# A change to a kernel

A Trainium2 kernel in Tile. Each change is traced through the code before it is run; then its result is given, and at the end why.

## The reference

~~~python
import jax, jax.numpy as jnp
from jax import lax
import numpy as np
D_MODEL = 1024
BATCH = 1
SEQ = 1024
DEPTH = 1
CHUNK = 64
MIX_WIDTH = D_MODEL
CONV_WIDTH = MIX_WIDTH // 2
RET_WIDTH = MIX_WIDTH - CONV_WIDTH
RET_HEADS = 4
RET_HEAD_DIM = RET_WIDTH // RET_HEADS
CONV_KERNEL = 31
D_FF = 4 * D_MODEL
ROPE_BASE = 10000.0
EPS = 1e-6
IN_WIDTH = 2 * CONV_WIDTH + 4 * RET_WIDTH
kernel_name = "hybrid_conv_retention_encoder"
def rms_norm(x, g):
    xf = x.astype(jnp.float32)
    y = xf * lax.rsqrt(jnp.mean(xf * xf, axis=-1, keepdims=True) + EPS)
    return (y * g.astype(jnp.float32)).astype(x.dtype)
def layer_norm(x, g, b):
    xf = x.astype(jnp.float32)
    mu = jnp.mean(xf, axis=-1, keepdims=True)
    var = jnp.mean(jnp.square(xf - mu), axis=-1, keepdims=True)
    y = (xf - mu) * lax.rsqrt(var + EPS)
    return (y * g.astype(jnp.float32) + b.astype(jnp.float32)).astype(x.dtype)
def conv_group(u, w_dw, b_dw, ln_g, ln_b):
    a, gate = jnp.split(u, 2, axis=-1)
    h = a * jax.nn.sigmoid(gate)
    h = lax.conv_general_dilated(
        h, w_dw[:, None, :], window_strides=(1,),
        padding=[(CONV_KERNEL - 1, 0)],
        dimension_numbers=("NWC", "WIO", "NWC"),
        feature_group_count=CONV_WIDTH) + b_dw
    h = layer_norm(h, ln_g, ln_b)
    return jax.nn.silu(h)
def rotary(x, cos, sin):
    x1, x2 = jnp.split(x, 2, axis=-1)
    c = cos[None, :, None, :]
    s = sin[None, :, None, :]
    return jnp.concatenate([x1 * c - x2 * s, x1 * s + x2 * c], axis=-1)
def chunk_retention(q, k, v):
    b, s, h, d = q.shape
    n = s // CHUNK
    dt = q.dtype
    q = q.reshape(b, n, CHUNK, h, d)
    k = k.reshape(b, n, CHUNK, h, d)
    v = v.reshape(b, n, CHUNK, h, d)
    log_gamma = jnp.log(1.0 - jnp.exp2(-5.0 - jnp.arange(h, dtype=jnp.float32)))
    idx = jnp.arange(CHUNK, dtype=jnp.float32)
    dist = jnp.abs(idx[:, None] - idx[None, :])
    d_intra = jnp.exp(log_gamma[:, None, None] * dist[None]).astype(dt)
    w_key = jnp.exp(log_gamma[:, None] * (CHUNK - 1 - idx)[None]).astype(dt)
    w_qry = jnp.exp(log_gamma[:, None] * (idx + 1.0)[None]).astype(dt)
    g_chunk = jnp.exp(log_gamma * CHUNK).astype(dt)[None, :, None, None]
    scores = jnp.einsum("bnihd,bnjhd->bnhij", q, k) * d_intra
    o_intra = jnp.einsum("bnhij,bnjhe->bnihe", scores, v)
    kv = jnp.einsum("bnjhd,hj,bnjhe->nbhde", k, w_key, v)
    def step(state, kv_c):
        return state * g_chunk + kv_c, state
    _, s_prev = lax.scan(step, jnp.zeros((b, h, d, d), dt), kv)
    o_inter = jnp.einsum("bnihd,hi,nbhde->bnihe", q, w_qry, s_prev)
    return (o_intra + o_inter).reshape(b, s, h, d)
def retention_group(q, k, v, g, norm_g, cos, sin):
    b, s, _ = q.shape
    q = rotary(q.reshape(b, s, RET_HEADS, RET_HEAD_DIM), cos, sin)
    k = rotary(k.reshape(b, s, RET_HEADS, RET_HEAD_DIM), cos, sin) * (RET_HEAD_DIM ** -0.5)
    v = v.reshape(b, s, RET_HEADS, RET_HEAD_DIM)
    o = chunk_retention(q, k, v)
    o = rms_norm(o, norm_g.reshape(RET_HEADS, RET_HEAD_DIM))
    return o.reshape(b, s, RET_WIDTH) * jax.nn.silu(g)
def setup_inputs(seed: int = 0) -> dict:
    key = jax.random.key(seed)
    ks = jax.random.split(key, 16)
    f32 = jnp.float32
    nrm = lambda k, shape, scale: jax.random.normal(k, shape, f32) * scale
    return {
        "x": nrm(ks[0], (BATCH, SEQ, D_MODEL), 1.0),
        "norm1_g": 1.0 + nrm(ks[1], (DEPTH, D_MODEL), 0.02),
        "w_in": nrm(ks[2], (DEPTH, D_MODEL, IN_WIDTH), D_MODEL ** -0.5),
        "conv_w": nrm(ks[3], (DEPTH, CONV_KERNEL, CONV_WIDTH), CONV_KERNEL ** -0.5),
        "conv_b": nrm(ks[4], (DEPTH, CONV_WIDTH), 0.02),
        "conv_ln_g": 1.0 + nrm(ks[5], (DEPTH, CONV_WIDTH), 0.02),
        "conv_ln_b": nrm(ks[6], (DEPTH, CONV_WIDTH), 0.02),
        "ret_norm_g": 1.0 + nrm(ks[7], (DEPTH, RET_WIDTH), 0.02),
        "w_out": nrm(ks[8], (DEPTH, MIX_WIDTH, D_MODEL), MIX_WIDTH ** -0.5),
        "norm2_g": 1.0 + nrm(ks[9], (DEPTH, D_MODEL), 0.02),
        "w_ff1": nrm(ks[10], (DEPTH, D_MODEL, D_FF), D_MODEL ** -0.5),
        "w_ff2": nrm(ks[11], (DEPTH, D_FF, D_MODEL), D_FF ** -0.5),
        "final_g": 1.0 + nrm(ks[12], (D_MODEL,), 0.02),
    }
def reference(x, norm1_g, w_in, conv_w, conv_b, conv_ln_g, conv_ln_b, ret_norm_g,
              w_out, norm2_g, w_ff1, w_ff2, final_g):
    s = x.shape[1]
    pos = jnp.arange(s, dtype=jnp.float32)
    inv_freq = ROPE_BASE ** (-jnp.arange(0, RET_HEAD_DIM, 2, dtype=jnp.float32) / RET_HEAD_DIM)
    ang = pos[:, None] * inv_freq[None, :]
    cos = jnp.cos(ang).astype(x.dtype)
    sin = jnp.sin(ang).astype(x.dtype)
    split_at = [2 * CONV_WIDTH + i * RET_WIDTH for i in range(4)]
    for l in range(DEPTH):
        h = rms_norm(x, norm1_g[l])
        u = h @ w_in[l]
        u_conv, q, k, v, g = jnp.split(u, split_at, axis=-1)
        a_out = conv_group(u_conv, conv_w[l], conv_b[l], conv_ln_g[l], conv_ln_b[l])
        b_out = retention_group(q, k, v, g, ret_norm_g[l], cos, sin)
        x = x + jnp.concatenate([a_out, b_out], axis=-1) @ w_out[l]
        h = rms_norm(x, norm2_g[l])
        x = x + jnp.square(jax.nn.relu(h @ w_ff1[l])) @ w_ff2[l]
    return rms_norm(x, final_g)
_first_inputs = setup_inputs
def setup_inputs(seed=0):
    import zlib
    import numpy as np
    out = dict(_first_inputs(seed))
    spreads = {}
    factors = {'norm1_g': 2.859,
     'conv_b': 15.958,
     'conv_ln_g': 46.488,
     'conv_ln_b': 52.475,
     'ret_norm_g': 20.415,
     'norm2_g': 10.484,
     'final_g': 8.263}
    for name, (base, spread) in spreads.items():
        noise = np.random.default_rng([zlib.crc32(name.encode()), seed]).standard_normal(out[name].shape)
        drawn = base * np.exp(spread * noise) if base else spread * noise
        out[name] = __import__('jax').numpy.asarray(drawn.astype(out[name].dtype))
    for name, factor in factors.items():
        out[name] = (out[name] * factor).astype(out[name].dtype)
    return out
_narrow_inputs = setup_inputs
def setup_inputs(seed=0):
    out = dict(_narrow_inputs(seed))
    wider = {'conv_ln_g': 4.18, 'conv_ln_b': 3.82, 'ret_norm_g': 3.73, 'final_g': 3.23}
    for name, times in wider.items():
        mean = out[name].mean()
        out[name] = (mean + times * (out[name] - mean)).astype(out[name].dtype)
    return out
_drawn_inputs = setup_inputs
def setup_inputs(seed=0):
    import zlib
    import numpy as np
    out = dict(_drawn_inputs(seed))
    spreads = {}
    factors = {}
    for name, (base, spread) in spreads.items():
        noise = np.random.default_rng([zlib.crc32(name.encode()), seed]).standard_normal(out[name].shape)
        drawn = base * np.exp(spread * noise) if base else spread * noise
        out[name] = __import__('jax').numpy.asarray(drawn.astype(out[name].dtype))
    for name, factor in factors.items():
        out[name] = (out[name] * factor).astype(out[name].dtype)
    return out
~~~

## The kernel

This version passes the check below.

~~~python
from contextlib import ExitStack, contextmanager
import concourse.bass as bass
import concourse.tile as tile
from concourse import mybir
from concourse.masks import make_identity
from concourse._compat import with_exitstack
F32 = mybir.dt.float32
F32R = mybir.dt.float32r
BF16 = mybir.dt.bfloat16
AF = mybir.ActivationFunctionType
ALU = mybir.AluOpType
PSUM = bass.MemoryType.PSUM
P = 128
D = 1024
S = 1024
CW = 512
H = 4
KT = 31
PAD = KT - 1
CHUNK = 64
FF = 4096
EPS = 1e-6
ND = D // P
NB = S // P
NC = CW // P
NF = FF // P
HALF = 512
GB = 2
NG = NB // GB
@with_exitstack
def hybrid_layer_kernel(
    ctx: ExitStack,
    tc: tile.TileContext,
    x: bass.AP,
    x_cols: bass.AP,
    w_in: bass.AP,
    w_out: bass.AP,
    w1: bass.AP,
    w2: bass.AP,
    vecs: bass.AP,
    final_g: bass.AP,
    trig: bass.AP,
    decay: bass.AP,
    out: bass.AP,
):
    nc = tc.nc
    pool = lambda name, bufs, **kw: ctx.enter_context(tc.tile_pool(name=name, bufs=bufs, **kw))
    const = pool("const", 1)
    blkp = pool("blkp", NB)
    wp = pool("wp", 13)
    rawp = pool("rawp", 2)
    cp = pool("cp", 7)
    sp = pool("sp", 11)
    tiny = pool("tiny", 8)
    ps = pool("ps", 4, space=PSUM)
    pr = pool("pr", 4, space=PSUM)
    @contextmanager
    def background():
        kept = tc.cur_priority
        tc.cur_priority = kept + 1_000_000
        yield
        tc.cur_priority = kept
    ident = const.tile([P, P], F32, name="ident")
    make_identity(nc, ident)
    mhalf = const.tile([P, H], F32, name="mhalf")
    nc.gpsimd.memset(mhalf, -0.5)
    eps1 = const.tile([P, 1], F32, name="eps1")
    nc.gpsimd.memset(eps1, EPS)
    minus1 = const.tile([P, 1], F32, name="minus1")
    nc.gpsimd.memset(minus1, -1.0)
    NV = vecs.shape[1]
    vec = const.tile([P, NV], F32, name="vec")
    o = 0
    cols = {}
    for nm, n in (("n1", ND), ("n2", ND), ("lg", NC), ("lb", NC), ("rg", NC), ("cb", NC), ("cw", NC * KT)):
        cols[nm] = o
        o += n
    col = lambda nm, i: vec[:, cols[nm] + i : cols[nm] + i + 1]
    trg = const.tile([P, 2, NB, 64], F32, name="trg")
    dec = const.tile([P, H * P + 2 * H], F32, name="dec")
    mask = dec[:, 0 : H * P].rearrange("p (h t) -> p h t", h=H)
    vdec = dec[:, H * P : H * P + H]
    oeps = dec[:, H * P + H : H * P + 2 * H]
    gblk = [(1.0 - 2.0 ** (-5 - h)) ** P for h in range(H)]
    ordered = {mybir.EngineType.PE, mybir.EngineType.Activation, mybir.EngineType.DVE}
    def load_raw(src, spare=False):
        if spare:
            raw = cp.tile(list(src.shape), F32, tag="c", name="raw")
        else:
            raw = rawp.tile(list(src.shape), F32, tag="raw", name="raw")
        nc.sync.dma_start(raw, src)
        return raw
    def split(raw, scales, on_dve=False):
        w = wp.tile([P, 2] + list(raw.shape[1:]), F32R, tag="w", name="w")
        if scales is None:
            nc.scalar.activation(w[:, 0], raw, AF.Copy)
            nc.vector.tensor_tensor(w[:, 1], raw, w[:, 0].bitcast(F32), ALU.subtract)
        else:
            for i, s in enumerate(scales):
                if on_dve:
                    nc.vector.tensor_scalar(w[:, 0, i], raw[:, i], s, None, ALU.mult)
                else:
                    nc.scalar.activation(w[:, 0, i], raw[:, i], AF.Copy, scale=s)
                nc.vector.scalar_tensor_tensor(
                    w[:, 1, i], raw[:, i], s, w[:, 0, i].bitcast(F32), ALU.mult, ALU.subtract
                )
        return w
    def load_split(src, scales):
        return split(load_raw(src), scales)
    def mm3(acc, lh, ll, rh, rl, first, last):
        nc.tensor.matmul(acc, lhsT=lh, rhs=rh, start=first, stop=False)
        nc.tensor.matmul(acc, lhsT=lh, rhs=rl, start=False, stop=False)
        nc.tensor.matmul(acc, lhsT=ll, rhs=rh, start=False, stop=last)
    def rstd_of(var, scale, n=1):
        m = tiny.tile([P, H], F32, tag="m", name="m")
        nc.gpsimd.tensor_scalar(m[:, :n], var, scale, EPS, ALU.mult, ALU.add)
        r = tiny.tile([P, H], F32, tag="r", name="r")
        nc.gpsimd.tensor_tensor(r[:, :n], m[:, :n], mhalf[:, :n], ALU.pow)
        return r
    def mean_sq(src):
        tr = sp.tile([P, D], BF16, tag="s", name="trash")
        ss = tiny.tile([P, 1], F32, tag="ss1", name="ss")
        nc.scalar.activation(tr, src, AF.Square, scale=D**-0.5, accum_out=ss)
        return ss
    class Columns:
        def __init__(self):
            self.tiles = {}
        def new(self, h):
            for g in range(2):
                for k in range(2):
                    self.tiles[h, g, k] = wp.tile([P, 4, HALF], F32R, tag="w", name="cols")
        def quad(self, g, k, t):
            return self.tiles[t // 4, g, k][:, :, (t % 4) * P : (t % 4 + 1) * P]
        def block(self, d, k, t):
            return self.quad(d // 4, k, t)[:, d % 4]
        def half(self, d, k, h):
            return self.tiles[h, d // 4, k][:, d % 4]
    def columns_of(src, dst, t):
        if t % 4 == 0:
            dst.new(t // 4)
        for g in range(2):
            pt = pr.tile([P, 4, P], F32, tag="r", name="pt")
            for i in range(4):
                d = 4 * g + i
                nc.tensor.transpose(out=pt[:, i], in_=src[:, d * P : (d + 1) * P], identity=ident)
            split_evac(pt, dst.quad(g, 0, t), dst.quad(g, 1, t))
    def split_evac(src, hi, lo):
        nc.scalar.activation(hi, src, AF.Copy)
        nc.vector.tensor_tensor(lo, src, hi.bitcast(F32), ALU.subtract)
    blk = [blkp.tile([P, 2, CW], F32, tag="blk", name=f"blk{b}") for b in range(NB)]
    flat = lambda b: blk[b].rearrange("p n e -> p (n e)")
    hT = Columns()
    n1_of = lambda i: [col("n1", 2 * i), col("n1", 2 * i + 1)]
    def chunk_w(c):
        return [load_split(w_in[c, i], n1_of(i)) for i in range(ND // 2)]
    def proj_tokens(w, b, acc, d, first, last):
        lh = hT.block(d, 0, b)
        ll = hT.block(d, 1, b)
        mm3(acc, lh, ll, w[d // 2][:, 0, d % 2], w[d // 2][:, 1, d % 2], first, last)
    def bank(i):
        if i % 2:
            return pr.tile([P, HALF], F32, tag="r", name="acc")
        return ps.tile([P, HALF], F32, tag="mm", name="acc")
    def proj_group(w, blocks, i=0):
        accs = [bank(i) for _ in blocks]
        for d in range(ND):
            for a, b in zip(accs, blocks):
                proj_tokens(w, b, a, d, d == 0, d == ND - 1)
        return accs
    r1 = {}
    def evac_v(b, acc):
        nc.vector.scalar_tensor_tensor(
            blk[b][:, 0].rearrange("p (h e) -> p h e", h=H),
            acc.rearrange("p (h e) -> p h e", h=H),
            r1[b],
            vdec.unsqueeze(2).broadcast_to([P, H, P]),
            ALU.mult,
            ALU.mult,
        )
    def load_cols(t, parts=1):
        raw = cp.tile([P, ND, P], F32, tag="c", name="xcol")
        n = ND // parts
        for i in range(parts):
            nc.sync.dma_start(raw[:, i * n : (i + 1) * n], x_cols[t, :, i * n : (i + 1) * n])
        return raw
    def split_cols(raw, t):
        if t % 4 == 0:
            hT.new(t // 4)
        for g in range(2):
            split_evac(raw[:, 4 * g : 4 * g + 4], hT.quad(g, 0, t), hT.quad(g, 1, t))
    def stats(t):
        xt = cp.tile([P, D], F32, tag="c", name="xt")
        nc.sync.dma_start(xt, x[t * P : (t + 1) * P, :])
        r1[t] = const.tile([P, 1], F32, name=f"r1_{t}")
        m = tiny.tile([P, 1], F32, tag="nmr", name="m1")
        nc.gpsimd.tensor_tensor(m, mean_sq(xt), eps1, ALU.add)
        nc.gpsimd.tensor_tensor(r1[t], m, mhalf[:, 0:1], ALU.pow)
    raws = [rawp.tile([P, 2, CW], F32, tag="raw", name="raw")]
    xc = [cp.tile([P, ND, P], F32, tag="c", name="xcol")]
    nc.sync.dma_start(xc[0][:, 0:4], x_cols[0, :, 0:4])
    nc.sync.dma_start(vec, vecs)
    nc.sync.dma_start(raws[0][:, 0], w_in[0, 0][:, 0])
    nc.sync.dma_start(raws[0][:, 1], w_in[0, 0][:, 1])
    nc.sync.dma_start(xc[0][:, 4:8], x_cols[0, :, 4:8])
    raws.append(load_raw(w_in[0, 1]))
    raws += [load_raw(w_in[0, i], spare=True) for i in range(2, 4)]
    xc.append(load_cols(1))
    nc.sync.dma_start(dec, decay)
    with tc.manual_schedule(engines=ordered):
        split_cols(xc[0], 0)
        wv = [split(raws[i], n1_of(i)) for i in range(ND // 2)]
        acc0 = bank(0)
        for d in range(ND):
            proj_tokens(wv, 0, acc0, d, d == 0, d == ND - 1)
        split_cols(xc[1], 1)
    stats(0)
    for t in range(1, 4):
        if t > 1:
            split_cols(xc[t], t)
        xc.append(load_cols(t + 1))
        stats(t)
        acc = bank(0)
        for d in range(ND):
            proj_tokens(wv, t, acc, d, d == 0, d == ND - 1)
        evac_v(t - 1, acc0)
        acc0 = acc
    evac_v(3, acc0)
    for t in range(4, NB):
        if t > 4:
            xc.append(load_cols(t))
        split_cols(xc[t], t)
        stats(t)
    for b, acc in zip(range(4, 8), proj_group(wv, range(4, 8))):
        evac_v(b, acc)
    nc.sync.dma_start(trg, trig)
    ones = const.tile([P, P], F32, name="ones")
    nc.gpsimd.memset(ones, 1.0)
    r1_row = []
    for h in range(2):
        pb = pr.tile([P, 4, P], F32, tag="r", name="pb")
        for i in range(4):
            diag = sp.tile([P, P], F32, tag="s", name="diag")
            nc.gpsimd.tensor_scalar(diag, ident, r1[4 * h + i], None, ALU.mult)
            nc.tensor.matmul(pb[:, i], lhsT=ones, rhs=diag, start=True, stop=True)
        row = sp.tile([P, HALF], F32, tag="s", name="row")
        nc.scalar.activation(row, pb.rearrange("p i t -> p (i t)"), AF.Copy)
        r1_row.append(row)
    glu = []
    wc = [chunk_w(1)]
    for c in range(2):
        w = wc[c]
        for j in range(2):
            if j == 1:
                if c == 0:
                    wc.append(chunk_w(2))
                else:
                    wk = chunk_w(3)
            accs = [bank(j) for _ in range(4)]
            for d in range(ND):
                for q in range(2):
                    lo = (2 * j + q) * P
                    for h in range(2):
                        mm3(
                            accs[2 * q + h],
                            w[d // 2][:, 0, d % 2, lo : lo + P],
                            w[d // 2][:, 1, d % 2, lo : lo + P],
                            hT.half(d, 0, h),
                            hT.half(d, 1, h),
                            d == 0,
                            d == ND - 1,
                        )
            g = cp.tile([P, PAD + S], F32, tag="c", name="glu")
            nc.gpsimd.memset(g[:, 0:PAD], 0.0)
            for h in range(2):
                zg = sp.tile([P, HALF], F32, tag="s", name="zg")
                nc.vector.tensor_tensor(zg, accs[2 + h], r1_row[h], ALU.mult)
                sg = sp.tile([P, HALF], F32, tag="s", name="sg")
                nc.scalar.activation(sg, zg, AF.Sigmoid)
                sr = sp.tile([P, HALF], F32, tag="s", name="sr")
                nc.gpsimd.tensor_tensor(sr, sg, r1_row[h], ALU.mult)
                nc.vector.tensor_tensor(
                    g[:, PAD + h * HALF : PAD + (h + 1) * HALF], accs[h], sr, ALU.mult
                )
            glu.append(g)
    ys = []
    with background():
        for c in range(NC):
            y = cp.tile([P, S], F32, tag="c", name="y")
            tap = lambda k: col("cw", c * KT + k)
            nc.vector.tensor_scalar(y, glu[c][:, 0:S], tap(0), col("cb", c), ALU.mult, ALU.add)
            for k in range(1, KT):
                nc.vector.scalar_tensor_tensor(y, glu[c][:, k : k + S], tap(k), y, ALU.mult, ALU.add)
            ys.append(y)
    def rotary(b, acc, dst):
        a4 = acc.rearrange("p (h k f) -> p h k f", h=H, k=2)
        t1 = sp.tile([P, CW], F32, tag="s", name="t1")
        t2 = sp.tile([P, H, 2, 64], F32, tag="s", name="t2")
        cos = trg[:, 0, b].unsqueeze(1).broadcast_to([P, 2 * H, 64])
        sin = trg[:, 1, b].unsqueeze(1).broadcast_to([P, H, 64])
        nc.vector.scalar_tensor_tensor(
            t1.rearrange("p (k f) -> p k f", f=64), acc.rearrange("p (k f) -> p k f", f=64), r1[b], cos, ALU.mult, ALU.mult
        )
        for k in range(2):
            nc.vector.scalar_tensor_tensor(t2[:, :, k], a4[:, :, 1 - k], r1[b], sin, ALU.mult, ALU.mult)
        t14 = t1.rearrange("p (h k f) -> p h k f", h=H, k=2)
        d4 = dst.rearrange("p (h k f) -> p h k f", h=H, k=2)
        nc.vector.tensor_tensor(d4[:, :, 0], t14[:, :, 0], t2[:, :, 0], ALU.subtract)
        nc.vector.tensor_tensor(d4[:, :, 1], t14[:, :, 1], t2[:, :, 1], ALU.add)
    w = wk
    for g in range(2):
        if g == 1:
            wq = chunk_w(4)
        for b, acc in zip(range(4 * g, 4 * g + 4), proj_group(w, range(4 * g, 4 * g + 4), g)):
            rotary(b, acc, blk[b][:, 1])
    state = [None]
    def rotated(b, acc):
        qr = sp.tile([P, CW], F32, tag="s", name="qr")
        rotary(b, acc, qr)
        return qr
    def retention(b, qr):
        v = blk[b][:, 0].rearrange("p (h e) -> p h e", h=H)
        k = blk[b][:, 1].rearrange("p (h e) -> p h e", h=H)
        pk = pr.tile([P, H, P], F32, tag="r", name="pk")
        for h in range(H):
            nc.tensor.transpose(out=pk[:, h], in_=k[:, h], identity=ident)
        kT = sp.tile([P, H, P], F32, tag="s", name="kT")
        nc.scalar.activation(kT, pk, AF.Copy)
        pq = pr.tile([P, H, P], F32, tag="r", name="pq")
        for h in range(H):
            nc.tensor.transpose(out=pq[:, h], in_=qr[:, h * P : (h + 1) * P], identity=ident)
        qT = sp.tile([P, H, P], F32, tag="s", name="qT")
        nc.scalar.activation(qT, pq, AF.Copy)
        psc = pr.tile([P, H, P], F32, tag="r", name="psc")
        for h in range(H):
            nc.tensor.matmul(psc[:, h], lhsT=kT[:, h], rhs=qT[:, h], start=True, stop=True)
        sT = sp.tile([P, H, P], F32, tag="s", name="sT")
        nc.vector.tensor_tensor(sT, psc, mask, ALU.mult)
        po = pr.tile([P, H, P], F32, tag="r", name="po")
        for h in range(H):
            nc.tensor.matmul(po[:, h], lhsT=sT[:, h], rhs=v[:, h], start=True, stop=state[0] is None)
            if state[0] is not None:
                nc.tensor.matmul(po[:, h], lhsT=qT[:, h], rhs=state[0][:, h], start=False, stop=True)
        if b < NB - 1:
            pkv = pr.tile([P, H, P], F32, tag="r", name="pkv")
            for h in range(H):
                nc.tensor.matmul(pkv[:, h], lhsT=k[:, h], rhs=v[:, h], start=True, stop=True)
            new = sp.tile([P, H, P], F32, tag="s", name="state")
            if state[0] is None:
                nc.scalar.activation(new, pkv, AF.Copy)
            else:
                for h in range(H):
                    nc.vector.scalar_tensor_tensor(
                        new[:, h], state[0][:, h], gblk[h], pkv[:, h], ALU.mult, ALU.add
                    )
            state[0] = new
        ss = tiny.tile([P, H], F32, tag="ss", name="sso")
        tr = sp.tile([P, H, P], BF16, tag="s", name="trash")
        for h in range(H):
            nc.scalar.activation(tr[:, h], po[:, h], AF.Square, scale=P**-0.5, accum_out=ss[:, h : h + 1])
        m = tiny.tile([P, H], F32, tag="m", name="mo")
        nc.gpsimd.tensor_tensor(m, ss, oeps, ALU.add)
        r = tiny.tile([P, H], F32, tag="r", name="ro")
        nc.gpsimd.tensor_tensor(r, m, mhalf, ALU.pow)
        for h in range(H):
            nc.scalar.activation(v[:, h], po[:, h], AF.Copy, scale=r[:, h : h + 1])
    waiting = []
    for g in range(NG):
        if g == NG - 1:
            wg = chunk_w(5)
        blocks = range(GB * g, GB * g + GB)
        accs = proj_group(wq, blocks)
        for b, qr in waiting:
            retention(b, qr)
        waiting = [(b, rotated(b, acc)) for b, acc in zip(blocks, accs)]
    def load_wo(first, scales):
        return [
            load_split(w_out[first + c].unsqueeze(1), [col("rg", c)] if scales else None) for c in range(NC)
        ]
    for g in range(NG):
        if g == NG - 1:
            wo = load_wo(NC, True)
        blocks = range(GB * g, GB * g + GB)
        accs = proj_group(wg, blocks)
        for b, qr in waiting:
            retention(b, qr)
        waiting = []
        for b, acc in zip(blocks, accs):
            sg = sp.tile([P, CW], F32, tag="s", name="sg")
            nc.scalar.activation(sg, acc, AF.Silu, scale=r1[b])
            nc.vector.tensor_tensor(blk[b][:, 0], blk[b][:, 0], sg, ALU.mult)
    def out_proj(wo, mh, ml):
        accs = []
        for n in range(2):
            acc = ps.tile([P, HALF], F32, tag="mm", name="acc")
            for c in range(NC):
                mm3(
                    acc, mh[:, c], ml[:, c],
                    wo[c][:, 0, 0, n * HALF : (n + 1) * HALF],
                    wo[c][:, 1, 0, n * HALF : (n + 1) * HALF],
                    c == 0, c == NC - 1,
                )
            accs.append(acc)
        return accs
    def split_tiles(src):
        mh = sp.tile([P, NC, P], F32R, tag="s", name="mh")
        ml = sp.tile([P, NC, P], F32R, tag="s", name="ml")
        split_evac(src, mh, ml)
        return mh, ml
    def ret_side(b):
        xr = [sp.tile([P, HALF], F32, tag="s", name="xr") for _ in range(2)]
        for n in range(2):
            nc.sync.dma_start(xr[n], x[b * P : (b + 1) * P, n * HALF : (n + 1) * HALF])
        pt = pr.tile([P, NC, P], F32, tag="r", name="pt")
        for c in range(NC):
            nc.tensor.transpose(out=pt[:, c], in_=blk[b][:, 0, c * P : (c + 1) * P], identity=ident)
        return split_tiles(pt), xr
    normed, sides = {}, {}
    def conv_norm(b):
        py = pr.tile([P, NC, P], F32, tag="r", name="py")
        for c in range(NC):
            nc.tensor.transpose(out=py[:, c], in_=ys[c][:, b * P : (b + 1) * P], identity=ident)
        st = tiny.tile([P, 6], F32, tag="st", name="st")
        nc.vector.bn_stats(st, py.rearrange("p c e -> p (c e)"))
        mv = tiny.tile([P, 2], F32, tag="mv", name="mv")
        nc.vector.bn_aggr(mv, st)
        r = rstd_of(mv[:, 1:2], 1.0)
        yn = sp.tile([P, CW], F32, tag="s", name="yn")
        nmr = tiny.tile([P, 1], F32, tag="nmr", name="nmr")
        nc.gpsimd.tensor_scalar(nmr, mv[:, 0:1], r[:, 0:1], -1.0, ALU.mult, ALU.mult)
        nc.scalar.activation(
            yn, py.rearrange("p c e -> p (c e)"), AF.Identity, bias=nmr[:, 0:1], scale=r[:, 0:1]
        )
        normed[b] = yn
    def conv_side(b):
        yn = normed.pop(b)
        pt = pr.tile([P, NC, P], F32, tag="r", name="pt")
        for c in range(NC):
            nc.tensor.transpose(out=pt[:, c], in_=yn[:, c * P : (c + 1) * P], identity=ident)
        a = sp.tile([P, NC, P], F32, tag="s", name="a")
        for c in range(NC):
            nc.scalar.activation(a[:, c], pt[:, c], AF.Silu, bias=col("lb", c), scale=col("lg", c))
        sides[b] = split_tiles(a)
    rsides = {}
    for b in range(2):
        rsides[b] = ret_side(b)
    for b in range(NB):
        if b + 2 < NB:
            rsides[b + 2] = ret_side(b + 2)
        if b == NB - 2:
            woa = load_wo(0, False)
        if b >= NB - 3:
            conv_norm(b - (NB - 3))
        if b >= NB - 2:
            conv_side(b - (NB - 2))
        (mh, ml), xr = rsides.pop(b)
        for n, acc in enumerate(out_proj(wo, mh, ml)):
            nc.vector.tensor_tensor(blk[b][:, n], acc, xr[n], ALU.add)
    h2T = Columns()
    r2 = {}
    for b in range(NB):
        if b + 3 < NB:
            conv_norm(b + 3)
        if b + 2 < NB:
            conv_side(b + 2)
        if b >= 1:
            columns_of(flat(b - 1), h2T, b - 1)
        for n, acc in enumerate(out_proj(woa, *sides.pop(b))):
            nc.vector.tensor_tensor(blk[b][:, n], acc, blk[b][:, n], ALU.add)
        r2[b] = const.tile([P, 1], F32, name=f"r2_{b}")
        m = tiny.tile([P, 1], F32, tag="nmr", name="m2")
        nc.gpsimd.tensor_tensor(m, mean_sq(flat(b)), eps1, ALU.add)
        nc.gpsimd.tensor_tensor(r2[b], m, minus1, ALU.pow)
    hid = {}
    def load_split1(f):
        return split(load_raw(w1[f]), [col("n2", d) for d in range(ND)])
    def ff1_half(f, w, h):
        acc = pr.tile([P, HALF], F32, tag="r", name="acc1")
        for d in range(ND):
            mm3(
                acc, w[:, 0, d], w[:, 1, d],
                h2T.half(d, 0, h),
                h2T.half(d, 1, h),
                d == 0, d == ND - 1,
            )
        rl = sp.tile([P, HALF], F32, tag="s", name="rl")
        nc.scalar.activation(rl, acc, AF.Relu)
        sq = sp.tile([P, HALF], F32, tag="s", name="sq")
        nc.vector.scalar_tensor_tensor(sq, acc, 0.0, rl, ALU.max, ALU.mult)
        hi, lo = hid[f]
        sl = slice(h * HALF, (h + 1) * HALF)
        split_evac(sq, hi[:, sl], lo[:, sl])
    def new_hid(f):
        hid[f] = (
            cp.tile([P, S], F32R, tag="c", name="hid_h"),
            cp.tile([P, S], F32R, tag="c", name="hid_l"),
        )
    def ff1(f):
        w = load_split1(f)
        new_hid(f)
        for h in range(2):
            ff1_half(f, w, h)
    fg = [sp.tile([P, HALF], F32, tag="s", name="fg") for _ in range(2)]
    for n in range(2):
        nc.sync.dma_start(fg[n], final_g[n * HALF : (n + 1) * HALF].partition_broadcast(P))
    def ff2_piece(w, fs, b, lo, hi):
        acc = ps.tile([P, hi - lo], F32, tag="mm", name="acc2")
        for i, f in enumerate(fs):
            h, l = hid[f]
            mm3(
                acc, h[:, b * P : (b + 1) * P], l[:, b * P : (b + 1) * P],
                w[i][:, 0, 0, lo:hi],
                w[i][:, 1, 0, lo:hi],
                i == 0, i == len(fs) - 1,
            )
        xb = flat(b)[:, lo:hi]
        nc.vector.scalar_tensor_tensor(xb, acc, r2[b], xb, ALU.mult, ALU.add)
        return xb
    def w2_of(fs):
        return [load_split(w2[f].unsqueeze(1), None) for f in fs]
    def ff2(fs):
        w = w2_of(fs)
        for b in range(NB):
            for n in range(2):
                ff2_piece(w, fs, b, n * HALF, (n + 1) * HALF)
    def store(b, r, x0=None):
        for n in range(2):
            ot = sp.tile([P, HALF], F32, tag="s", name="ot")
            if n == 0 and x0 is not None:
                nc.scalar.activation(ot, x0, AF.Copy, scale=r)
            else:
                nc.vector.scalar_tensor_tensor(ot, blk[b][:, n], r, fg[n], ALU.mult, ALU.mult)
            nc.sync.dma_start(out[b * P : (b + 1) * P, n * HALF : (n + 1) * HALF], ot)
    def ff2_last(fs):
        w = w2_of(fs)
        rs = []
        for b in range(NB):
            last = b == NB - 1
            cuts = [0, HALF, D - HALF // 2, D] if last else [0, HALF, D]
            var = eps1
            for i, (lo, hi) in enumerate(zip(cuts, cuts[1:])):
                xb = ff2_piece(w, fs, b, lo, hi)
                tr = sp.tile([P, HALF], BF16, tag="s", name="trash")
                ss = tiny.tile([P, 1], F32, tag="ss1", name="ss")
                nc.scalar.activation(tr[:, : hi - lo], xb, AF.Square, scale=D**-0.5, accum_out=ss)
                more = tiny.tile([P, 1], F32, tag="nmr", name="var")
                nc.gpsimd.tensor_tensor(more, var, ss, ALU.add)
                var = more
                if i == 0 and b > 0:
                    store(b - 1, rs[b - 1])
                if last and i == 0:
                    x0 = sp.tile([P, HALF], F32, tag="s", name="x0")
                    nc.gpsimd.tensor_tensor(x0, xb, fg[0], ALU.mult)
            r = tiny.tile([P, 1], F32, tag="r1", name="r")
            nc.gpsimd.tensor_tensor(r, var, mhalf[:, 0:1], ALU.pow)
            rs.append(r)
        store(NB - 1, r, x0)
    ws = [load_split1(f) for f in range(2)]
    for f in range(2):
        new_hid(f)
    for h in range(2):
        for f in range(2):
            ff1_half(f, ws[f], h)
            if h == 0:
                if f == 0:
                    columns_of(flat(NB - 1), h2T, NB - 1)
    cuts = [0] + list(range(3, NF - 3, 2)) + [NF - 3, NF]
    groups = [list(range(a, b)) for a, b in zip(cuts, cuts[1:])]
    for f in groups[0][2:]:
        ff1(f)
    for i, fs in enumerate(groups[:-1]):
        nxt = groups[i + 1]
        if i > 0:
            ff1(nxt[0])
        ff2(fs)
        for f in nxt[i > 0 :]:
            ff1(f)
    ff2_last(groups[-1])
def _constants():
    import numpy as np
    e = -np.arange(0, P, 2, dtype=np.float64) / P
    inv = (10000.0**e).astype(np.float32)
    ang = (np.arange(S, dtype=np.float32)[:, None] * inv[None, :]).astype(np.float32).astype(np.float64)
    trig = np.stack([np.cos(ang), np.sin(ang)]).astype(np.float32)
    trig = trig.reshape(2, NB, P, 64).transpose(2, 0, 1, 3)
    lg = np.log(1.0 - 2.0 ** (-5.0 - np.arange(H)))
    i = np.arange(P, dtype=np.float64)
    s, t = i[:, None], i[None, :]
    d = np.where(s // CHUNK == t // CHUNK, np.abs(t - s), t - s)
    seen = (s // CHUNK) <= (t // CHUNK)
    dec = np.zeros((P, H * P + 2 * H))
    for h in range(H):
        dec[:, h * P : (h + 1) * P] = np.where(seen, np.exp(lg[h] * (d - (P - 1 - s) - (t + 1))), 0.0)
        dec[:, H * P + h] = np.exp(lg[h] * (P - 1 - i))
        dec[:, H * P + H + h] = EPS * P * np.exp(-2.0 * lg[h] * (i + 1))
    return np.ascontiguousarray(trig), dec.astype(np.float32)
def kernel(x, norm1_g, w_in, conv_w, conv_b, conv_ln_g, conv_ln_b, ret_norm_g, w_out, norm2_g, w_ff1, w_ff2, final_g):
    import numpy as np
    import concourse.bacc as bacc
    from concourse.bass_utils import run_bass_kernel_spmd as run
    pcol = lambda v: np.asarray(v).reshape(-1, P).T
    wi = np.asarray(w_in)[0]
    q0 = 2 * CW
    chunks = [wi[:, q0 + 2 * CW : q0 + 3 * CW]]
    for c in range(2):
        for_a = [wi[:, (2 * c + j) * P : (2 * c + j + 1) * P] for j in range(2)]
        for_g = [wi[:, CW + (2 * c + j) * P : CW + (2 * c + j + 1) * P] for j in range(2)]
        chunks.append(np.concatenate([for_a[0], for_g[0], for_a[1], for_g[1]], axis=1))
    chunks += [wi[:, q0 + CW : q0 + 2 * CW], wi[:, q0 : q0 + CW], wi[:, q0 + 3 * CW : q0 + 4 * CW]]
    trig, decay = _constants()
    cw = np.asarray(conv_w)[0].T.reshape(NC, P, KT).transpose(1, 0, 2).reshape(P, NC * KT)
    arrays = {
        "x": np.asarray(x)[0],
        "x_cols": np.asarray(x)[0].reshape(NB, P, ND, P).transpose(0, 3, 2, 1),
        "w_in": np.stack(chunks).reshape(6, ND // 2, 2, P, CW).transpose(0, 1, 3, 2, 4),
        "w_out": np.asarray(w_out)[0].reshape(2 * NC, P, D),
        "w1": np.asarray(w_ff1)[0].reshape(ND, P, NF, P).transpose(2, 1, 0, 3),
        "w2": np.asarray(w_ff2)[0].reshape(NF, P, D),
        "vecs": np.concatenate(
            [pcol(norm1_g), pcol(norm2_g), pcol(conv_ln_g), pcol(conv_ln_b), pcol(ret_norm_g), pcol(conv_b), cw], axis=1
        ),
        "final_g": np.asarray(final_g),
        "trig": trig,
        "decay": decay,
    }
    nc = bacc.Bacc("TRN2", target_bir_lowering=False, num_devices=1)
    ins, args = {}, []
    for name, a in arrays.items():
        a = np.ascontiguousarray(a)
        ins[f"in_{name}_dram"] = a
        args.append(nc.dram_tensor(f"in_{name}_dram", a.shape, mybir.dt.from_np(a.dtype), kind="ExternalInput").ap())
    args.append(nc.dram_tensor("out_0_dram", (S, D), F32, kind="ExternalOutput").ap())
    with tile.TileContext(nc) as tc:
        hybrid_layer_kernel(tc, *args)
    r = run(nc, [ins], core_ids=[0])
    return r.results[0]["out_0_dram"].reshape(1, S, D)
~~~

## The check

Each version is built for the chip and then run in the instruction-level simulator with its race detector on. The run must end, and the outputs must be finite and agree with the reference within bounds. A version can fail by a data race, a semaphore race, a deadlock, NaN or inf, wrong values, a read of memory that it has not written, or a refusal by the build. The simulator fills memory that was never written with NaN and refuses most reads of bytes that still belong to an earlier tile. Tile gives a tile its slot at its first write; tiles of one tag take their slots in the order in which the code first writes them, while other ready work may be reordered; a deadlock over slots is found when the kernel is built.

## Change 1, to the kernel above

~~~diff
--- before.py
+++ after.py
@@ -27,6 +27,7 @@
 HALF = 512
 GB = 2
 NG = NB // GB
+QUOTA = (11, 11, 11, 20, 30, 24, 17)
 @with_exitstack
 def hybrid_layer_kernel(
     ctx: ExitStack,
@@ -77,11 +78,10 @@
         o += n
     col = lambda nm, i: vec[:, cols[nm] + i : cols[nm] + i + 1]
     trg = const.tile([P, 2, NB, 64], F32, name="trg")
-    dec = const.tile([P, H * P + 2 * H], F32, name="dec")
+    dec = const.tile([P, H * P + 2 * NB * H], F32, name="dec")
     mask = dec[:, 0 : H * P].rearrange("p (h t) -> p h t", h=H)
-    vdec = dec[:, H * P : H * P + H]
-    oeps = dec[:, H * P + H : H * P + 2 * H]
-    gblk = [(1.0 - 2.0 ** (-5 - h)) ** P for h in range(H)]
+    vdec = dec[:, H * P : H * P + NB * H].rearrange("p (b h) -> p b h", b=NB)
+    oeps = dec[:, H * P + NB * H :].rearrange("p (b h) -> p b h", b=NB)
     ordered = {mybir.EngineType.PE, mybir.EngineType.Activation, mybir.EngineType.DVE}
     def load_raw(src, spare=False):
         if spare:
@@ -90,27 +90,25 @@
             raw = rawp.tile(list(src.shape), F32, tag="raw", name="raw")
         nc.sync.dma_start(raw, src)
         return raw
-    def split(raw, scales, on_dve=False):
+    def split(raw, scales, rows=False):
         w = wp.tile([P, 2] + list(raw.shape[1:]), F32R, tag="w", name="w")
-        if scales is None:
-            nc.scalar.activation(w[:, 0], raw, AF.Copy)
-            nc.vector.tensor_tensor(w[:, 1], raw, w[:, 0].bitcast(F32), ALU.subtract)
-        else:
-            for i, s in enumerate(scales):
-                if on_dve:
-                    nc.vector.tensor_scalar(w[:, 0, i], raw[:, i], s, None, ALU.mult)
-                else:
-                    nc.scalar.activation(w[:, 0, i], raw[:, i], AF.Copy, scale=s)
+        for i in range(raw.shape[1]) if rows or scales else [slice(None)]:
+            if scales is None:
+                nc.scalar.activation(w[:, 0, i], raw[:, i], AF.Copy)
+                nc.vector.tensor_tensor(w[:, 1, i], raw[:, i], w[:, 0, i].bitcast(F32), ALU.subtract)
+            else:
+                nc.scalar.activation(w[:, 0, i], raw[:, i], AF.Copy, scale=scales[i])
                 nc.vector.scalar_tensor_tensor(
-                    w[:, 1, i], raw[:, i], s, w[:, 0, i].bitcast(F32), ALU.mult, ALU.subtract
+                    w[:, 1, i], raw[:, i], scales[i], w[:, 0, i].bitcast(F32), ALU.mult, ALU.subtract
                 )
         return w
     def load_split(src, scales):
         return split(load_raw(src), scales)
+    pe_log, tap_log = [], []
     def mm3(acc, lh, ll, rh, rl, first, last):
         nc.tensor.matmul(acc, lhsT=lh, rhs=rh, start=first, stop=False)
         nc.tensor.matmul(acc, lhsT=lh, rhs=rl, start=False, stop=False)
-        nc.tensor.matmul(acc, lhsT=ll, rhs=rh, start=False, stop=last)
+        pe_log.append(nc.tensor.matmul(acc, lhsT=ll, rhs=rh, start=False, stop=last))
     def rstd_of(var, scale, n=1):
         m = tiny.tile([P, H], F32, tag="m", name="m")
         nc.gpsimd.tensor_scalar(m[:, :n], var, scale, EPS, ALU.mult, ALU.add)
@@ -150,9 +148,8 @@
     blk = [blkp.tile([P, 2, CW], F32, tag="blk", name=f"blk{b}") for b in range(NB)]
     flat = lambda b: blk[b].rearrange("p n e -> p (n e)")
     hT = Columns()
-    n1_of = lambda i: [col("n1", 2 * i), col("n1", 2 * i + 1)]
     def chunk_w(c):
-        return [load_split(w_in[c, i], n1_of(i)) for i in range(ND // 2)]
+        return [load_split(w_in[c, i], None) for i in range(ND // 2)]
     def proj_tokens(w, b, acc, d, first, last):
         lh = hT.block(d, 0, b)
         ll = hT.block(d, 1, b)
@@ -173,7 +170,7 @@
             blk[b][:, 0].rearrange("p (h e) -> p h e", h=H),
             acc.rearrange("p (h e) -> p h e", h=H),
             r1[b],
-            vdec.unsqueeze(2).broadcast_to([P, H, P]),
+            vdec[:, b].unsqueeze(2).broadcast_to([P, H, P]),
             ALU.mult,
             ALU.mult,
         )
@@ -183,11 +180,13 @@
         for i in range(parts):
             nc.sync.dma_start(raw[:, i * n : (i + 1) * n], x_cols[t, :, i * n : (i + 1) * n])
         return raw
-    def split_cols(raw, t):
-        if t % 4 == 0:
+    def split_cols(raw, t, ds=range(ND)):
+        if t % 4 == 0 and ds[0] == 0:
             hT.new(t // 4)
-        for g in range(2):
-            split_evac(raw[:, 4 * g : 4 * g + 4], hT.quad(g, 0, t), hT.quad(g, 1, t))
+        for d in ds:
+            hi, lo = hT.block(d, 0, t), hT.block(d, 1, t)
+            nc.scalar.activation(hi, raw[:, d], AF.Copy, scale=col("n1", d))
+            nc.vector.scalar_tensor_tensor(lo, raw[:, d], col("n1", d), hi.bitcast(F32), ALU.mult, ALU.subtract)
     def stats(t):
         xt = cp.tile([P, D], F32, tag="c", name="xt")
         nc.sync.dma_start(xt, x[t * P : (t + 1) * P, :])
@@ -197,18 +196,22 @@
         nc.gpsimd.tensor_tensor(r1[t], m, mhalf[:, 0:1], ALU.pow)
     raws = [rawp.tile([P, 2, CW], F32, tag="raw", name="raw")]
     xc = [cp.tile([P, ND, P], F32, tag="c", name="xcol")]
+    nc.sync.dma_start(vec, vecs)
     nc.sync.dma_start(xc[0][:, 0:4], x_cols[0, :, 0:4])
-    nc.sync.dma_start(vec, vecs)
     nc.sync.dma_start(raws[0][:, 0], w_in[0, 0][:, 0])
     nc.sync.dma_start(raws[0][:, 1], w_in[0, 0][:, 1])
+    raws.append(load_raw(w_in[0, 1]))
     nc.sync.dma_start(xc[0][:, 4:8], x_cols[0, :, 4:8])
-    raws.append(load_raw(w_in[0, 1]))
     raws += [load_raw(w_in[0, i], spare=True) for i in range(2, 4)]
     xc.append(load_cols(1))
     nc.sync.dma_start(dec, decay)
     with tc.manual_schedule(engines=ordered):
-        split_cols(xc[0], 0)
-        wv = [split(raws[i], n1_of(i)) for i in range(ND // 2)]
+        warm = tiny.tile([P, 1], F32, tag="ss1", name="warm")
+        nc.scalar.activation(warm, mhalf[:, 0:1], AF.Square)
+        split_cols(xc[0], 0, range(4))
+        wv = [split(raws[i], None, rows=True) for i in range(2)]
+        split_cols(xc[0], 0, range(4, 8))
+        wv += [split(raws[i], None, rows=True) for i in range(2, ND // 2)]
         acc0 = bank(0)
         for d in range(ND):
             proj_tokens(wv, 0, acc0, d, d == 0, d == ND - 1)
@@ -245,7 +248,7 @@
         row = sp.tile([P, HALF], F32, tag="s", name="row")
         nc.scalar.activation(row, pb.rearrange("p i t -> p (i t)"), AF.Copy)
         r1_row.append(row)
-    glu = []
+    glu, marks = [], []
     wc = [chunk_w(1)]
     for c in range(2):
         w = wc[c]
@@ -282,14 +285,17 @@
                     g[:, PAD + h * HALF : PAD + (h + 1) * HALF], accs[h], sr, ALU.mult
                 )
             glu.append(g)
+            marks.append(len(pe_log))
     ys = []
     with background():
         for c in range(NC):
             y = cp.tile([P, S], F32, tag="c", name="y")
             tap = lambda k: col("cw", c * KT + k)
-            nc.vector.tensor_scalar(y, glu[c][:, 0:S], tap(0), col("cb", c), ALU.mult, ALU.add)
+            nc.scalar.activation(y, glu[c][:, 0:S], AF.Identity, bias=col("cb", c), scale=tap(0))
             for k in range(1, KT):
-                nc.vector.scalar_tensor_tensor(y, glu[c][:, k : k + S], tap(k), y, ALU.mult, ALU.add)
+                tap_log.append(
+                    nc.vector.scalar_tensor_tensor(y, glu[c][:, k : k + S], tap(k), y, ALU.mult, ALU.add)
+                )
             ys.append(y)
     def rotary(b, acc, dst):
         a4 = acc.rearrange("p (h k f) -> p h k f", h=H, k=2)
@@ -312,7 +318,9 @@
             wq = chunk_w(4)
         for b, acc in zip(range(4 * g, 4 * g + 4), proj_group(w, range(4 * g, 4 * g + 4), g)):
             rotary(b, acc, blk[b][:, 1])
+    marks.append(len(pe_log))
     state = [None]
+    pstate = pr.tile([P, H, P], F32, tag="r", name="pstate")
     def rotated(b, acc):
         qr = sp.tile([P, CW], F32, tag="s", name="qr")
         rotary(b, acc, qr)
@@ -330,64 +338,55 @@
             nc.tensor.transpose(out=pq[:, h], in_=qr[:, h * P : (h + 1) * P], identity=ident)
         qT = sp.tile([P, H, P], F32, tag="s", name="qT")
         nc.scalar.activation(qT, pq, AF.Copy)
+        old = state[0]
+        if b < NB - 1:
+            for h in range(H):
+                nc.tensor.matmul(
+                    pstate[:, h], lhsT=k[:, h], rhs=v[:, h], start=b == 0, stop=b == NB - 2, skip_group_check=True
+                )
+            state[0] = sp.tile([P, H, P], F32, tag="s", name="state")
+            nc.scalar.activation(state[0], pstate, AF.Copy)
+        yield
         psc = pr.tile([P, H, P], F32, tag="r", name="psc")
         for h in range(H):
             nc.tensor.matmul(psc[:, h], lhsT=kT[:, h], rhs=qT[:, h], start=True, stop=True)
         sT = sp.tile([P, H, P], F32, tag="s", name="sT")
         nc.vector.tensor_tensor(sT, psc, mask, ALU.mult)
+        yield
         po = pr.tile([P, H, P], F32, tag="r", name="po")
         for h in range(H):
-            nc.tensor.matmul(po[:, h], lhsT=sT[:, h], rhs=v[:, h], start=True, stop=state[0] is None)
-            if state[0] is not None:
-                nc.tensor.matmul(po[:, h], lhsT=qT[:, h], rhs=state[0][:, h], start=False, stop=True)
-        if b < NB - 1:
-            pkv = pr.tile([P, H, P], F32, tag="r", name="pkv")
-            for h in range(H):
-                nc.tensor.matmul(pkv[:, h], lhsT=k[:, h], rhs=v[:, h], start=True, stop=True)
-            new = sp.tile([P, H, P], F32, tag="s", name="state")
-            if state[0] is None:
-                nc.scalar.activation(new, pkv, AF.Copy)
-            else:
-                for h in range(H):
-                    nc.vector.scalar_tensor_tensor(
-                        new[:, h], state[0][:, h], gblk[h], pkv[:, h], ALU.mult, ALU.add
-                    )
-            state[0] = new
+            nc.tensor.matmul(po[:, h], lhsT=sT[:, h], rhs=v[:, h], start=True, stop=old is None)
+            if old is not None:
+                nc.tensor.matmul(po[:, h], lhsT=qT[:, h], rhs=old[:, h], start=False, stop=True)
         ss = tiny.tile([P, H], F32, tag="ss", name="sso")
         tr = sp.tile([P, H, P], BF16, tag="s", name="trash")
         for h in range(H):
             nc.scalar.activation(tr[:, h], po[:, h], AF.Square, scale=P**-0.5, accum_out=ss[:, h : h + 1])
         m = tiny.tile([P, H], F32, tag="m", name="mo")
-        nc.gpsimd.tensor_tensor(m, ss, oeps, ALU.add)
+        nc.gpsimd.tensor_tensor(m, ss, oeps[:, b], ALU.add)
         r = tiny.tile([P, H], F32, tag="r", name="ro")
         nc.gpsimd.tensor_tensor(r, m, mhalf, ALU.pow)
         for h in range(H):
             nc.scalar.activation(v[:, h], po[:, h], AF.Copy, scale=r[:, h : h + 1])
+        yield
+    def retain(waiting):
+        runs = [retention(b, qr) for b, qr in waiting]
+        for _ in range(3):
+            for run in runs:
+                next(run)
     waiting = []
     for g in range(NG):
         if g == NG - 1:
             wg = chunk_w(5)
         blocks = range(GB * g, GB * g + GB)
         accs = proj_group(wq, blocks)
-        for b, qr in waiting:
-            retention(b, qr)
+        retain(waiting)
         waiting = [(b, rotated(b, acc)) for b, acc in zip(blocks, accs)]
+    marks.append(len(pe_log))
     def load_wo(first, scales):
         return [
             load_split(w_out[first + c].unsqueeze(1), [col("rg", c)] if scales else None) for c in range(NC)
         ]
-    for g in range(NG):
-        if g == NG - 1:
-            wo = load_wo(NC, True)
-        blocks = range(GB * g, GB * g + GB)
-        accs = proj_group(wg, blocks)
-        for b, qr in waiting:
-            retention(b, qr)
-        waiting = []
-        for b, acc in zip(blocks, accs):
-            sg = sp.tile([P, CW], F32, tag="s", name="sg")
-            nc.scalar.activation(sg, acc, AF.Silu, scale=r1[b])
-            nc.vector.tensor_tensor(blk[b][:, 0], blk[b][:, 0], sg, ALU.mult)
     def out_proj(wo, mh, ml):
         accs = []
         for n in range(2):
@@ -414,6 +413,20 @@
         for c in range(NC):
             nc.tensor.transpose(out=pt[:, c], in_=blk[b][:, 0, c * P : (c + 1) * P], identity=ident)
         return split_tiles(pt), xr
+    rsides = {}
+    for g in range(NG):
+        if g == NG - 1:
+            wo = load_wo(NC, True)
+        blocks = range(GB * g, GB * g + GB)
+        accs = proj_group(wg, blocks)
+        retain(waiting)
+        waiting = []
+        for b, acc in zip(blocks, accs):
+            sg = sp.tile([P, CW], F32, tag="s", name="sg")
+            nc.scalar.activation(sg, acc, AF.Silu, scale=r1[b])
+            nc.vector.tensor_tensor(blk[b][:, 0], blk[b][:, 0], sg, ALU.mult)
+            if b in (4, 5):
+                rsides[b - 4] = ret_side(b - 4)
     normed, sides = {}, {}
     def conv_norm(b):
         py = pr.tile([P, NC, P], F32, tag="r", name="py")
@@ -440,9 +453,7 @@
         for c in range(NC):
             nc.scalar.activation(a[:, c], pt[:, c], AF.Silu, bias=col("lb", c), scale=col("lg", c))
         sides[b] = split_tiles(a)
-    rsides = {}
-    for b in range(2):
-        rsides[b] = ret_side(b)
+    marks.append(len(pe_log))
     for b in range(NB):
         if b + 2 < NB:
             rsides[b + 2] = ret_side(b + 2)
@@ -455,6 +466,19 @@
         (mh, ml), xr = rsides.pop(b)
         for n, acc in enumerate(out_proj(wo, mh, ml)):
             nc.vector.tensor_tensor(blk[b][:, n], acc, xr[n], ALU.add)
+    marks.append(len(pe_log))
+    i = 0
+    for (a, b), n in zip(zip(marks, marks[1:]), QUOTA):
+        for j in range(n):
+            if i < len(tap_log):
+                pe = pe_log[min(a + (b - a) * j // n, len(pe_log) - 1)]
+                tc.add_manual_dep(
+                    tap_log[i].ins if hasattr(tap_log[i], "ins") else tap_log[i],
+                    (pe.ins if hasattr(pe, "ins") else pe).name,
+                    mybir.DependencyInfo(mybir.DependencyClass.NoSync, mybir.DependencyReason.DATA),
+                    reason="VectorE's time goes to the matmuls first",
+                )
+            i += 1
     h2T = Columns()
     r2 = {}
     for b in range(NB):
@@ -587,11 +611,12 @@
     s, t = i[:, None], i[None, :]
     d = np.where(s // CHUNK == t // CHUNK, np.abs(t - s), t - s)
     seen = (s // CHUNK) <= (t // CHUNK)
-    dec = np.zeros((P, H * P + 2 * H))
+    dec = np.zeros((P, H * P + 2 * NB * H))
     for h in range(H):
-        dec[:, h * P : (h + 1) * P] = np.where(seen, np.exp(lg[h] * (d - (P - 1 - s) - (t + 1))), 0.0)
-        dec[:, H * P + h] = np.exp(lg[h] * (P - 1 - i))
-        dec[:, H * P + H + h] = EPS * P * np.exp(-2.0 * lg[h] * (i + 1))
+        dec[:, h * P : (h + 1) * P] = np.where(seen, np.exp(lg[h] * (d - (t - s))), 0.0)
+        for b in range(NB):
+            dec[:, H * P + b * H + h] = np.exp(lg[h] * (P - 1 - i - P * b))
+            dec[:, H * P + (NB + b) * H + h] = EPS * P * np.exp(-2.0 * lg[h] * (P * (b - 1) + i + 1))
     return np.ascontiguousarray(trig), dec.astype(np.float32)
 def kernel(x, norm1_g, w_in, conv_w, conv_b, conv_ln_g, conv_ln_b, ret_norm_g, w_out, norm2_g, w_ff1, w_ff2, final_g):
     import numpy as np
~~~

### Trace

1. Hunks in order.
 - `QUOTA`, seven numbers.
 - `dec` grows to 512 + 64 columns; `vdec` and `oeps` become per block; `gblk` goes.
 - `split` loses `on_dve` and gains `rows`; `mm3` logs its last matmul.
 - n1 moves from the `w_in` split to `split_cols`.
 - Load order changes and `warm` is added.
 - Tap 0 moves to ScalarE; other taps are logged.
 - `pstate`, a pr tile, accumulates the state across blocks.
 - `retention` becomes a three-stage generator driven by `retain`.
 - The gate loop moves after `ret_side`; sides 0 and 1 are built early.
 - `marks` and manual dependencies tie taps to matmuls.
 - `_constants` has new exponents.

2. `dec`: 576 columns on both sides. `vdec` is columns 512..543 viewed [P,8,4], and the host writes `H*P + b*H + h`. `oeps` is 544..575, written at `H*P + (NB+b)*H + h`. Both match, and growth is 224 bytes per partition.

3. Does the decay algebra hold? v carries γ^(127-s-128b). The mask carries γ^(d-(t-s)). The product is γ^d·γ^(127-t-128b). A past key gives γ^(127-s_global), which is the wanted γ^(t_global-s_global) times the same row factor γ^(127-t_global). The row factor cancels in the rms norm if eps scales by its square; the exponent -2(128(b-1)+i+1) equals 2(127-i-128b). It agrees. The largest factor, head 0, b=7, t=127, is exp(28.4), about 2e12; outputs near 1e16 square to about 1e32, under the fp32 limit.

4. Scaling by n1: `hi` is Copy(raw·n1) and `lo` is raw·n1 - hi, with n1 indexed by input dimension d, so w_in may stay unscaled. `vec` is now loaded first and is read through tracked tiles. `split` with `slice(None)` handles [P,2,512] and [P,1,1024]; with scales, lengths are 1 for rg and 8 for n2, equal to `raw.shape[1]`.

5. Manual schedule: `hT.new(0)` makes four w tiles; two are written in `split_cols(..., range(4))`, then two wv tiles, then the other two, then two more wv tiles. That is 8 of 13 slots. `warm` reads `mhalf`, set by a memset. Nothing blocks.

6. `marks` gets 4 entries in the glu loops, then one after k, one after q, one before the output loop and one after it: 8 marks and 7 intervals. There are 4·30 = 120 taps and the first six quotas sum to 107, so tap 119 is j=12 in the last interval. That interval has 8·2·4 = 64 entries; 64·12//17 = 45, in block 5. Can block 5's projection depend on all taps? `conv_norm(0)` comes at b=5 and needs `ys`, but block 5's accumulators are in ps, its sides were made at b=3, and `ret_side(7)` is written before `py`. `woa` comes only at b=6. No cycle. Tap 30 of window 3 needs `glu[1]`, produced in window 1. In cp, four glu plus three y fill 7 slots; the fourth y waits for `glu[0]`, which frees after its 30 taps.

7. sp pressure: two early sides hold 8 slots, leaving 3 for `sg`. `ret_side(2)` asks for 4 more, 12 against 11, but `out_proj` of block 0 needs only ready tiles and ps banks and then frees four. In `retain`, the two qr, the old state, two kT, two qT and two states make 9; the two sT make at most 11, with qr free by then. Later stages free kT and qT.

8. pr: `pstate` occupies one of 4 slots from block 0 to block 6. Stage one takes `pk` and `pq`, each freed by a ScalarE copy, with three slots left. `psc` for two blocks and `po` for two blocks also fit.

9. Does `pstate` hold the running sum? It is [128,4,128] F32, 2048 bytes per partition, exactly one bank. The writes are `nc.tensor.matmul(pstate[:, h], ..., start=b == 0, stop=b == NB - 2, skip_group_check=True)`. By the Trainium skill's PSUM page, a matmul with the first flag clears the has_written bits of the whole 2 KiB bank on the quadrants it writes, leaving the data alone. All 128 partitions are written, so all quadrants are covered.
 - b=0, h=0: clears the bank, writes columns 0..127, sets their bits.
 - h=1: clears the bank, head 0's bits included; sets 128..255.
 - h=2, h=3: likewise. At the end only 384..511 have bits set; data of all four heads is right, so the state copied for block 1 is right.
 - b=1, start False: heads 0, 1 and 2 find clear bits and overwrite; head 3 adds. Block 0's k·v is lost for three heads.
 - b=2 to b=6: all bits set, all heads add. The loss stays.

10. Does some line close this? `skip_group_check=True` only turns a check off and changes no bits. No memset seeds `pstate`, and one would not restore the b=0 product. ScalarE reads do not alter bits, as the same page states. The interleaving of `retain` runs stage one of b=0 fully before b=1, so no other order arises. `po` is different: each head's start=False matmul directly follows its own start, before the next head's start clears anything.

11. Size of the error: from block 2 on, `old` lacks block 0. Across 128 positions γ^128 is about 0.017 for head 0, 0.13 for head 1 and 0.37 for head 2. Head 2 at the start of block 2 loses a contribution weighted near a third of the recent one, and it fades in later blocks. The head norm does not hide a missing component, and `ret_norm_g` near 20 carries it into `w_out` and the feed-forward. All values remain finite, and every byte read was written.

12. Weighing: scheduling, slots, shapes and decay constants close. The bank-wide clear by four starts in `pstate` happens on every schedule and raises no error, only a wrong sum. The forecast is finite wrong output from block 2 onward.

Verdict before the run: it gives wrong values (chance of passing: 6 in 100).

### Result

The version gave wrong values.

~~~text
output 0 (1, 1024, 1024): relative error 3.331e-02 (under 2e-2 is asked for); farthest at (0, 257, 278): -9.041796684265137 for -4.208199977874756
~~~

## Trying a fix

Step 9 found it: four `start=b == 0` matmuls share `pstate`'s bank. The message's farthest index, row 257, is row 1 of block 2, the first block whose `old` lacks block 0; 3.331e-02 exceeds 2e-2. Only h=0 may clear the bank.

~~~diff
--- before.py
+++ after.py
@@ -343,5 +343,5 @@
             for h in range(H):
                 nc.tensor.matmul(
-                    pstate[:, h], lhsT=k[:, h], rhs=v[:, h], start=b == 0, stop=b == NB - 2, skip_group_check=True
+                    pstate[:, h], lhsT=k[:, h], rhs=v[:, h], start=b == 0 and h == 0, stop=b == NB - 2, skip_group_check=True
                 )
             state[0] = sp.tile([P, H, P], F32, tag="s", name="state")
~~~

At block 0, head 0 clears the bank's bits; heads 1 to 3 find their columns clear and overwrite, setting them. All four then add through block 6. The risk is a reordering that puts head 0 after another head, but all four read the same ready `k` and `v` tiles and keep program order. No slot or byte is added, and `po` restarts safely per head. A masked second error seems unlikely. Chance of passing: 93 in 100.

The patched version passed the check.

The pass confirms that one clear per bank restores the heads' sums in the simulator (the patched version was not run on a chip). It cures the fault: the bits now survive into block 1, no order is added, and the in-bank accumulation of the change is kept. The patch does rest on head 0 being issued first. `po` needs no mending, since each head adds before the next start.

## Why change 1 failed

The deciding rule is on the Trainium skill's PSUM page: a first-flag matmul clears the has_written bits, not the data, over the whole 2 KiB bank on every quadrant it writes. The page reports this as measured on trn2 with no error raised, so a chip would also give wrong sums (not run). Before the change `pkv` also started four heads in one bank, but no later matmul accumulated there; VectorE made the sum.

The trace in hindsight. Step 9 decided it by following the bits through b=0 and b=1. Step 10 rightly separated `po` and noted that `skip_group_check=True` changes no bits. Recounted and holding: 224 bytes of growth, 120 taps against 107 in six quotas, entry 45 in block 5, and γ^128 near 0.017, 0.13 and 0.37. Step 3's "outputs near 1e16" is an estimate without printed support; the pass of the patched version, with the same decay constants, settles that doubt for the check's inputs. That pass also settles, for the build and simulator, the slot and dependency doubts of steps 5 to 8.

To carry over. When several accumulation groups on disjoint columns are open at once in one PSUM bank and quadrant, follow the has_written bits through each start. While any of them still has to add, only the first matmul issued in that bank and quadrant may carry the first flag; on trn2 the region may instead be zeroed first and no matmul carry it.
